# A change to a kernel

A Trainium2 kernel in raw Bass. Each change is traced through the code before it is run; then its result is given, and at the end why.

## The inputs

From the reference program:

~~~python
D_MODEL = 1024
BATCH = 1
SEQ = 1024
DEPTH = 1
MIX_WIDTH = D_MODEL
GLA_WIDTH = MIX_WIDTH // 2
GLA_HEADS = 4
GLA_DV = GLA_WIDTH // GLA_HEADS
GLA_DK = GLA_DV // 2
GLA_GATE_RANK = 16
GLA_GATE_NORMALIZER = 16.0
GLA_CHUNK = 64
SB_WIDTH = MIX_WIDTH - GLA_WIDTH
SB_HEAD_DIM = 64
SB_HEADS = SB_WIDTH // SB_HEAD_DIM
SB_BLOCK = 128
MEM_LEN = 256
MEM_HEADS = 4
MEM_HEAD_DIM = D_MODEL // MEM_HEADS
D_FF = -(-8 * D_MODEL // (3 * 256)) * 256
RMS_EPS = 1e-6
GLA_QK_W = GLA_HEADS * GLA_DK
GLA_V_W = GLA_HEADS * GLA_DV
IN_SIZES = (GLA_QK_W, GLA_QK_W, GLA_V_W, GLA_V_W, GLA_GATE_RANK, SB_WIDTH, SB_WIDTH, SB_WIDTH)
D_IN = sum(IN_SIZES)
kernel_name = "hybrid_gla_stickbreaking_memxattn_swiglu"
_drawn_inputs = setup_inputs
def setup_inputs(seed: int = 0) -> dict:
    key = jax.random.key(seed)
    ks = jax.random.split(key, 24)
    f32 = jnp.float32
    def w(k, shape, fan_in):
        return jax.random.normal(k, (DEPTH,) + shape, f32) * (fan_in ** -0.5)
    def gain(k, n):
        return 1.0 + 0.01 * jax.random.normal(k, (DEPTH, n), f32)
    return {
        "x": jax.random.normal(ks[0], (BATCH, SEQ, D_MODEL), f32),
        "mem": jax.random.normal(ks[1], (BATCH, MEM_LEN, D_MODEL), f32),
        "mix_norm_w": gain(ks[2], D_MODEL),
        "w_in": w(ks[3], (D_MODEL, D_IN), D_MODEL),
        "w_gk_up": w(ks[4], (GLA_GATE_RANK, GLA_QK_W), GLA_GATE_RANK),
        "b_gk": 0.1 * jax.random.normal(ks[5], (DEPTH, GLA_QK_W), f32),
        "gla_norm_w": gain(ks[6], GLA_DV),
        "sb_norm_w": gain(ks[7], SB_HEAD_DIM),
        "w_out": w(ks[8], (MIX_WIDTH, D_MODEL), MIX_WIDTH),
        "xattn_norm_w": gain(ks[9], D_MODEL),
        "mem_norm_w": gain(ks[10], D_MODEL),
        "w_mq": w(ks[11], (D_MODEL, D_MODEL), D_MODEL),
        "w_mkv": w(ks[12], (D_MODEL, 2 * D_MODEL), D_MODEL),
        "mq_norm_w": gain(ks[13], MEM_HEAD_DIM),
        "mk_norm_w": gain(ks[14], MEM_HEAD_DIM),
        "w_mo": w(ks[15], (D_MODEL, D_MODEL), D_MODEL),
        "ffn_norm_w": gain(ks[16], D_MODEL),
        "w_gate_up": w(ks[17], (D_MODEL, 2 * D_FF), D_MODEL),
        "w_down": w(ks[18], (D_FF, D_MODEL), D_FF),
    }
def setup_inputs(seed=0):
    import zlib
    import numpy as np
    out = dict(_drawn_inputs(seed))
    spreads = {}
    factors = {'mix_norm_w': 4.708,
     'b_gk': 3.433,
     'gla_norm_w': 8.0,
     'sb_norm_w': 8.0,
     'xattn_norm_w': 8.0,
     'mem_norm_w': 8.0,
     'mq_norm_w': 8.0,
     'mk_norm_w': 8.0,
     'ffn_norm_w': 8.0}
    for name, (base, spread) in spreads.items():
        noise = np.random.default_rng([zlib.crc32(name.encode()), seed]).standard_normal(out[name].shape)
        drawn = base * np.exp(spread * noise) if base else spread * noise
        out[name] = __import__('jax').numpy.asarray(drawn.astype(out[name].dtype))
    for name, factor in factors.items():
        out[name] = (out[name] * factor).astype(out[name].dtype)
    return out
~~~

## The kernel

This version passes the check below. Parts that the changes do not touch are left out, as marked.

~~~python
from contextlib import ExitStack
import concourse.bass as bass
from concourse import mybir
ACT = mybir.ActivationFunctionType
ALU = mybir.AluOpType
AX = mybir.AxisListType
F32 = mybir.dt.float32
F32R = mybir.dt.float32r
BF16 = mybir.dt.bfloat16
ds = bass.ds
P = 128
SEQ = 1024
D = 1024
KT = D // P
TT = SEQ // P
HALF = 512
PW = 256
MEM = 256
DFF = 2816
EPS = 1e-6
GH, GDK, GDV = 4, 64, 128
SBK = 32
NSB = P // SBK
GCLAMP = 38.0 * 16.0
NHEADS_SB = 8
MASKED = -1.0e30
LINEAR = 40.0
COL_QG, COL_KG, COL_VG, COL_GG, COL_GK, COL_QS, COL_KS, COL_VS = 0, 256, 512, 1024, 1536, 1552, 2064, 2576
PHASES = [
    ("h1", 16, 0, 16, 0), ("qkg", 8, 8, 0, 2), ("gk", 2, 2, 0, 1), ("gkpre", 4, 4, 0, 0),
    ("gv", 32, 32, 0, 4), ("gla", 0, 0, 0, 0), ("qks", 16, 16, 0, 4), ("vs", 16, 16, 0, 2),
    ("stick", 0, 0, 0, 0), ("mix", 16, 0, 16, 0), ("mem", 8, 0, 8, 0), ("wout", 32, 0, 32, 4),
    ("memkv", 16, 16, 0, 8), ("kt", 4, 4, 0, 0), ("h2", 16, 0, 16, 0), ("q", 20, 16, 4, 4),
    ("xatt", 0, 0, 0, 0), ("wmo", 32, 0, 32, 4), ("h3", 16, 0, 16, 0), ("ffn", 0, 0, 0, 0),
]
NCH = DFF // PW
def starts():
    at, g, a, d, w = {}, 0, 0, 0, 0
    for name, ng, na, nd, nw in PHASES:
        at[name] = (g, a, d, w)
        g, a, d, w = g + ng, a + na, d + nd, w + nw
    return at
AT = starts()
FFN_G, FFN_A, FFN_D, FFN_W = AT["ffn"]
def panel_ends():
    ends = []
    for name, ng, _, _, nw in PHASES:
        for n in range(nw):
            ends.append(AT[name][0] + ng // nw * (n + 1))
    return ends
PANEL_END = panel_ends()
MKV_W = AT["memkv"][3]
HI_ON_ACT = range(MKV_W, MKV_W + 10)
class Steps:
    def __init__(self, eng, sem):
        self.eng, self.sem, self.done, self.more = eng, sem, 0, 0
    def mark(self, ins):
        ins.then_inc(self.sem, 1)
        self.done += 1
    def settle(self):
        self.eng.wait_ge(self.sem, self.done + self.more)
    def enter(self, i, per, step=1):
        self.first, self.per, self.more = self.done, per, i * (per // step)
    def leave(self, iters):
        assert self.done - self.first == self.per, self.done - self.first
        self.done, self.more = self.first + self.per * iters, 0
def build(nc, x, mem, mix_norm_w, w_in, w_gk_up, b_gk, gla_norm_w, sb_norm_w, w_out,
# ... lines 68 to 72 left out
    def weight(w):
        return w.rearrange("l (k p) n -> p (l k) n", p=P)
# ... lines 75 to 84 left out
    with ExitStack() as ctx:
        BASE = 16512
        def at(name, kb, shape, dt=F32):
            return nc.alloc_sbuf_tensor_at(name, shape, dt, offset=BASE + int(kb * 1024))
        def sem(name):
            return ctx.enter_context(nc.semaphore(name))
# ... lines 91 to 93 left out
        LENT_RAW, LENT = 16, 56
        H = 72
        hhi = at("hhi", H, [P, KT, SEQ], F32R)
        hlo = at("hlo", H + 32, [P, KT, SEQ], F32R)
        M, X = 136, 168
        xres = at("xres", X, [P, TT, D])
# ... lines 100 to 102 left out
        C = 200
        ident = at("ident", C, [P, P])
        tri = at("tri", C + 0.5, [P, P])
        nones = at("nones", C + 1, [P, P])
        gmask = at("gmask", C + 1.5, [P, P])
        tri_r = at("tri_r", C + 2, [P, P], F32R)
        negm = at("negm", C + 2.5, [P, P])
        wgu16 = at("wgu16", C + 3, [16, 256])
# ... lines 111 to 122 left out
        kx = [at(f"kx{b}", M + 16 + 4 * b, [P, 2, NSB, P]) for b in range(2)]
        bsum = at("bsum", M + 24, [P, 2, SEQ])
        vg = at("vg", X, [P, TT, 512])
        qg = at("qg", X + 16, [P, 2, SEQ])
        kg = at("kg", X + 24, [P, 2, SEQ])
        gtmp = at("gtmp", M + 16, [P, 2, SEQ])
        lrt = at("lrt", LENT, [16, SEQ])
        qx = [at(f"qx{b}", LENT + 3 * b, [P, 3, 2, P]) for b in range(2)]
        at_sb = at("at_sb", LENT + 6, [P, 2, 2, P])
        kdt = at("kdt", LENT + 8, [P, 2 * P])
        state = at("state", LENT + 9, [P, 2, P])
        decay = [at(f"decay{b}", LENT + 10 + 0.125 * b, [P, 2]) for b in range(2)]
        gsq = at("gsq", LENT + 10.5, [P, 512])
        qs = at("qs", M + 16, [P, 4, SEQ])
        ks = at("ks", X, [P, 4, SEQ])
        vs = at("vs", X + 16, [P, TT, 512])
        os_ = at("os_", M + 16, [P, 4, TT, P])
        junk_os = at("junk_os", LENT, [P, 2, D])
        kst = [at(f"kst{r}", LENT + 4 * r, [P, SEQ], F32R) for r in range(2)]
        qst = [at(f"qst{r}", LENT + 8 + 4 * r, [P, SEQ], F32R) for r in range(2)]
        qlo = at("qlo", H + 60, [P, SEQ], F32R)
        el = at("el", H, [P, 6 * HALF])
        sphi = [at(f"sphi{b}", H + 12 + 4 * b, [P, SEQ], F32R) for b in range(2)]
        splo = [at(f"splo{b}", H + 20 + 4 * b, [P, SEQ], F32R) for b in range(2)]
        later = [at(f"later{b}", H + 28 + 4 * b, [P, SEQ]) for b in range(2)]
        att = [at(f"att{b}", H + 36 + 4 * b, [P, SEQ]) for b in range(2)]
        memx = at("memx", LENT_RAW, [P, 2, D])
        mhi = at("mhi", M + 16, [P, KT, MEM], F32R)
        mlo = at("mlo", M + 24, [P, KT, MEM], F32R)
        kraw = at("kraw", M, [P, 2, D])
        ksq = at("ksq", M + 8, [P, 8, PW])
        khat = at("khat", LENT, [P, KT, MEM])
        vmem = at("vmem", LENT + 8, [P, 2, D])
        qt = at("qt", M, [P, KT, SEQ])
        qsq = at("qsq", LENT_RAW, [P, 4, HALF])
        prob = at("prob", LENT_RAW, [P, 4, MEM])
        probt = at("probt", LENT_RAW + 4, [P, 8, P])
        fhi = at("fhi", M, [P, 2, SEQ], F32R)
        flo = at("flo", M + 8, [P, 2, SEQ], F32R)
        fgate = at("fgate", M + 16, [P, 4, HALF])
        fhid = at("fhid", M + 24, [P, 4, HALF])
        ps_all = ctx.enter_context(nc.psum_tensor("ps_all", [P, 8, HALF], F32))
        ps = [ps_all[:, b, :] for b in range(8)]
        raw_landed = [sem(f"raw_landed{s}") for s in range(3)]
        w_split = sem("w_split")
        x_landed = [sem(f"x_landed{n}") for n in range(2)]
        xr_landed = sem("xr_landed")
        small_landed = sem("small_landed")
        mem_landed = sem("mem_landed")
        out_landed = sem("out_landed")
        pe_groups, act_freed, dve_freed = sem("pe_groups"), sem("act_freed"), sem("dve_freed")
        consts_ready = sem("consts_ready")
        wcols_turned, wcols_ready = sem("wcols_turned"), sem("wcols_ready")
        rstd_ready, diag_ready, hi_ready = sem("rstd_ready"), sem("diag_ready"), sem("hi_ready")
        mem_scaled, w_hi = sem("mem_scaled"), sem("w_hi")
        act_step, dve_step, pool_step = sem("act_step"), sem("dve_step"), sem("pool_step")
        g_log = sem("g_log")
        g_x, g_e, g_m, g_t, g_a, g_at = (sem(n) for n in ("g_x", "g_e", "g_m", "g_t", "g_a", "g_at"))
        g_kd, g_o, g_kv, g_s, g_r, g_out = (sem(n) for n in ("g_kd", "g_o", "g_kv", "g_s", "g_r", "g_out"))
        st_kq, st_z, st_a, st_l, st_sp = (sem(n) for n in ("st_kq", "st_z", "st_a", "st_l", "st_sp"))
        st_hi, st_lo = sem("st_hi"), sem("st_lo")
        st_arg, st_att, st_av = (sem(n) for n in ("st_arg", "st_att", "st_av"))
        st_sq, st_ss, st_r, st_o = (sem(n) for n in ("st_sq", "st_ss", "st_r", "st_o"))
        kn_ready, q_copied, q_squared = sem("kn_ready"), sem("q_copied"), sem("q_squared")
        rq_ready = sem("rq_ready")
        c_s, c_nb, c_e, c_p, c_t, c_pt = (sem(n) for n in ("c_s", "c_nb", "c_e", "c_p", "c_t", "c_pt"))
        c_o, c_lo = sem("c_o"), sem("c_lo")
        f_hid, f_hi, f_lo = sem("f_hid"), sem("f_hi"), sem("f_lo")
        WC_MIX, WC_XA, WC_MEM, WC_FFN, WC_GLA, WC_SB, WC_MQ, WC_MK, WC_BGK = 0, 8, 16, 24, 32, 33, 34, 36, 38
        def key_tile(n):
            return 7 - n % 8
        def span(buf, n, a=None):
            a = key_tile(n) * P if a is None else a
            bank, shift = ((0, HALF), (1, HALF), (2, HALF), (3, HALF), (4, 0), (0, 0), (2, 0), (4, 0))[n % 8]
            return buf[:, bank * HALF + a - shift:bank * HALF + SEQ - shift]
        zb = ps_all[:, 0:6, :].rearrange("p b c -> p (b c)")
        class StickPair:
            def __init__(self, i, first=False, past=False):
                self.i, self.first, self.past = i, first, past
            def has(self, n):
                return not (self.first and n < 0) and not (self.past and n >= 0)
            def count(self, n):
                return self.i * 16 + n + 1
            def wait(self, eng, signal, n):
                if not (self.first and n < 0):
                    eng.wait_ge(signal, self.count(n))
            def pair(self, n):
                return self.i if n >= 0 else self.i - 1
        def stick(eng, step, counted=None, per=0):
            first = StickPair(0, first=True)
            for k in range(16):
                step(first, k)
            with eng.Fori(0, 3) as j:
                if counted:
                    counted.enter(j, per)
                for k in range(16):
                    step(StickPair(j + 1), k)
                if counted:
                    counted.leave(3)
            last = StickPair(4, past=True)
            for k in range(7):
                step(last, k)
        block = ctx.enter_context(nc.Block())
        @block.sync
        def _(sp):
            for hf in range(2):
                for t in range(4 * hf, 4 * hf + 4):
                    sp.dma_start(xres[:, t, :], x_t[:, t, :]).then_inc(x_landed[hf], 16)
                if hf == 0:
                    sp.wait_ge(consts_ready, 1)
                    rows = [(WC_MIX, mix_norm_w), (WC_XA, xattn_norm_w), (WC_MEM, mem_norm_w),
                            (WC_FFN, ffn_norm_w), (WC_GLA, gla_norm_w), (WC_MQ, mq_norm_w),
                            (WC_MK, mk_norm_w), (WC_BGK, b_gk)]
                    for r, w in rows:
                        n = w.shape[1] // P
                        sp.dma_start(wrows[r:r + n, :], w.rearrange("l (r c) -> (l r) c", c=P)).then_inc(small_landed, 16)
                    for j in range(2):
                        sp.dma_start(wrows[WC_SB:WC_SB + 1, 64 * j:64 * j + 64], sb_norm_w).then_inc(small_landed, 16)
                    sp.dma_start(wgu16[:, :], w_gk_up.rearrange("l r c -> (l r) c")).then_inc(small_landed, 16)
            for p, (view, col) in enumerate(panels):
                if p >= 2:
                    sp.wait_ge(w_split, p - 1)
                sp.dma_start(raw[p % 2][:], view[:, :, col:col + PW]).then_inc(raw_landed[p % 2], 16)
                if p == AT["wout"][3] + 1:
                    sp.wait_ge(st_o, NHEADS_SB)
                    for t in range(TT):
                        sp.dma_start(xres[:, t, :], x_t[:, t, :]).then_inc(xr_landed, 16)
                if p == AT["gv"][3]:
                    sp.wait_ge(pe_groups, AT["qkg"][0])
                    sp.dma_start(memx[:], mem_t).then_inc(mem_landed, 16)
            def load_gate(slot, c):
                sp.dma_start(raw[slot][:], wgu_v[:, :, ds(c * PW, PW)]).then_inc(raw_landed[slot], 16)
            def load_up(slot, c):
                sp.dma_start(raw[slot][:], wgu_v[:, :, ds(c * PW + DFF, PW)]).then_inc(raw_landed[slot], 16)
            def load_down(slot, c):
                dst = raw[slot][:].rearrange("p (k a) n -> p k (a n)", k=2)
                sp.dma_start(dst, wdn_v[:, ds(c * 2, 2), :]).then_inc(raw_landed[slot], 16)
            sp.wait_ge(w_split, FFN_W)
# ... lines 261 to 277 left out
        def _(pool):
            st = Steps(pool, pool_step)
            for t, v in ((ident, 0.0), (tri, -1.0), (nones, -1.0), (gmask, 1.0), (negm, MASKED), (ones1, 1.0)):
                st.mark(pool.memset(t[:], v))
            st.mark(pool.memset(wrows[:], 0.0))
            st.settle()
            def tri_select(t, op, base, mult, step, fill):
                return pool.affine_select(out=t[:], in_=t[:], compare_op=op, fill=fill, base=base,
                                          pattern=[[step, P]], channel_multiplier=mult)
# ... lines 287 to 289 left out
            st.mark(tri_select(negm, ALU.is_ge, 0, 1, -1, 0.0))
            st.settle()
            st.mark(pool.tensor_copy(tri_r[:], tri[:]))
            st.mark(pool.tensor_copy(ident_b[:], ident[:]))
            pool.tensor_copy(negm_b[:], negm[:]).then_inc(consts_ready, 1)
            def tick():
                st.mark(pool.tensor_tensor(ptick[0:1], ones1[0:1, 0:1], ones1[0:1, 0:1], ALU.mult))
            def settled():
                st.settle()
                tick()
            def stage(i, r):
# ... lines 301 to 311 left out
                if isinstance(i, int) and r == 0:
                    pool.wait_ge(act_freed, AT["stick"][1])
                pool.tensor_tensor(qlo[own], qq, qst[r][own].bitcast(F32), ALU.subtract).then_inc(st_kq, 1)
                pool.wait_ge(st_kq, i * 2 + r + 1)
                tick()
            def stage_stick():
# ... lines 318 to 322 left out
                with pool.Fori(0, 3) as j:
                    st.enter(j, 20)
                    for r in range(2):
                        st.settle()
                        pool.wait_ge(st_z, j * 16 + 8 * r + 8)
                        tick()
                        stage(j + 1, r)
                    st.leave(3)
                st.settle()
            def split(slot):
                tick()
                st.mark(pool.tensor_copy(whi[slot][:], raw[slot][:]))
                st.settle()
                low(slot)
            def low(slot):
                pool.tensor_tensor(wlo[slot][:], raw[slot][:], whi[slot][:].bitcast(F32),
                                   ALU.subtract).then_inc(w_split, 1)
# ... lines 340 to 373 left out
        def _(pe):
            def phase(name):
                _, a, d, _ = AT[name]
                if a:
                    pe.wait_ge(act_freed, a)
                if d:
                    pe.wait_ge(dve_freed, d)
            def prep(name, src, diag_base):
                d0 = AT[name][2]
                for hf in range(2):
                    if diag_base is not None:
                        pe.wait_ge(diag_ready, diag_base + hf + 1)
                    for k in range(KT):
                        g = hf * KT + k
                        if g >= 8:
                            pe.wait_ge(dve_freed, d0 + g - 7)
                        for n in range(4):
                            dst = ps[g % 8][:, n * P:(n + 1) * P]
                            if diag_base is None:
                                ins = pe.transpose(dst, src(4 * hf + n, k), ident[:])
                            else:
                                ins = pe.matmul(dst, src(4 * hf + n, k), diag[:, 4 * hf + n, :], start=True, stop=True)
                        ins.then_inc(pe_groups, 1)
            def three(dst, s_hi, s_lo, m_hi, m_lo, first, last):
                pe.matmul(dst, s_hi, m_hi, start=first, stop=False)
                pe.matmul(dst, s_lo, m_hi, start=False, stop=False)
                return pe.matmul(dst, s_hi, m_lo, start=False, stop=last)
            def feature_panel(slot, bank0, tiles=2, wait_free=None):
                for j in range(tiles):
# ... lines 403 to 411 left out
            def token_panel(slot, bank0, a_hi, a_lo, tiles, wait_free=None):
                for t in range(tiles):
                    if wait_free is not None:
                        wait_free(t)
                    for k in range(KT):
                        ins = three(ps[bank0 + t][:, 0:PW], a_hi[:, k, t * P:(t + 1) * P], a_lo[:, k, t * P:(t + 1) * P],
                                    whi[slot][:, k, :], wlo[slot][:, k, :], k == 0, k == KT - 1)
                    ins.then_inc(pe_groups, 1)
            def feature_phase(name):
                _, a0, _, w0 = AT[name]
                n = [nw for nm, _, _, _, nw in PHASES if nm == name][0]
                phase(name)
                with pe.Fori(0, n // 2) as i:
                    for j in range(2):
                        pe.wait_ge(w_split, i * 2 + w0 + j + 1)
                        feature_panel((w0 + j) % 2, 4 * j, wait_free=lambda g: pe.wait_ge(act_freed, i * 8 + a0 + 4 * j + g - 7))
            def token_phase(name, freed, f0):
                w0 = AT[name][3]
                n = [nw for nm, _, _, _, nw in PHASES if nm == name][0]
                phase(name)
                with pe.Fori(0, n // 2) as i:
                    for j in range(2):
                        pe.wait_ge(w_split, i * 2 + w0 + j + 1)
                        token_panel((w0 + j) % 2, 0, hhi, hlo, TT,
                                    wait_free=lambda t: pe.wait_ge(freed, i * 16 + f0 + 8 * j + t - 7))
# ... lines 437 to 448 left out
            for pr in range(2):
                for hf in range(2):
                    pe.matmul(ps[2 * pr + hf], wgu16[:, pr * P:(pr + 1) * P], lrt[:, hf * HALF:(hf + 1) * HALF],
                              start=True, stop=True).then_inc(pe_groups, 1)
            token_phase("gv", act_freed, AT["gv"][1])
            phase("gla")
            def gla_scores(c, b):
                pe.wait_ge(g_m, c + 1)
                for pr in range(2):
                    ins = pe.transpose(ps[2][:, pr * P:(pr + 1) * P], qx[b][:, 2, pr, :], ident[:])
                ins.then_inc(g_t, 1)
                for pr in range(2):
                    for r in range(2):
                        rows = slice(64 * r, 64 * r + 64)
                        for s in range(NSB):
                            ins = pe.matmul(ps[r][:, pr * P + s * SBK:pr * P + (s + 1) * SBK], kx[b][rows, pr, s, :],
                                            qx[b][rows, 0, pr, s * SBK:(s + 1) * SBK], start=True, stop=True)
                ins.then_inc(g_a, 1)
            def gla_outputs(c, b):
                pe.wait_ge(g_at, c + 1)
                pe.wait_ge(g_s, c + 1)
                for h in range(GH):
                    pr, r = h // 2, h % 2
                    dst = ps[5 + r][:, pr * GDV:(pr + 1) * GDV]
                    pe.matmul(dst, at_sb[:, r, pr, :], vg[:, ds(c, 1), h * GDV:(h + 1) * GDV],
                              start=(pr == 0), stop=False, skip_group_check=True)
                    rows = slice(64 * r, 64 * r + 64)
                    ins = pe.matmul(dst, qx[b][rows, 1, pr, :], state[rows, pr, :],
                                    start=False, stop=True, skip_group_check=True)
                ins.then_inc(g_o, 1)
                pe.wait_ge(g_kd, c + 1)
                for pr in range(2):
                    ins = pe.matmul(ps[3 + pr][:, 0:2 * GDV], kdt[:, pr * P:(pr + 1) * P],
                                    vg[:, ds(c, 1), pr * 2 * GDV:(pr + 1) * 2 * GDV], start=True, stop=True)
                ins.then_inc(g_kv, 1)
            def gla_turn(c, b, more):
                gla_outputs(c, b)
                if more:
                    gla_scores(c + 1, 1 - b)
            gla_scores(0, 0)
            with pe.Fori(0, TT - 2, 2) as c:
                gla_turn(c, 0, True)
                gla_turn(c + 1, 1, True)
            gla_turn(TT - 2, 0, True)
            gla_turn(TT - 1, 1, False)
            pe.wait_ge(g_out, TT)
            feature_phase("qks")
            token_phase("vs", act_freed, AT["vs"][1])
            phase("stick")
            def pieces(c0):
                return [(c0, HALF), (HALF, SEQ)] if c0 < HALF else [(c0, SEQ)]
            def scores(sp, n):
                r, s = n // 8, key_tile(n)
                sp.wait(pe, st_att, n - 3)
                if n % 8 == 0:
                    pe.wait_ge(st_kq, sp.i * 2 + r + 1)
                own = slice(64 * r, 64 * r + 64)
                tile = slice(s * P, (s + 1) * P)
                for a, b in pieces(s * P):
                    dst = span(zb, n, a)[:, 0:b - a]
                    pe.matmul(dst, kst[r][:, tile], qst[r][:, a:b], start=True, stop=False, skip_group_check=True)
                    pe.matmul(dst, kst[r][own, tile], qlo[own, a:b], start=False, stop=False, skip_group_check=True)
                ins = pe.matmul(span(zb, n)[:, 0:P], ident_b[:], negm_b[:], start=False, stop=False, skip_group_check=True)
                ins.then_inc(st_z, 1)
            def exponent(sp, n):
                s = key_tile(n)
                sp.wait(pe, st_lo, n)
                if s < 7:
                    for a, b in pieces((s + 1) * P):
                        pe.matmul(span(zb, n, a)[:, 0:b - a], nones[:], later[(n - 1) % 2][:, a:b],
                                  start=False, stop=False, skip_group_check=True)
                for a, b in pieces(s * P):
                    dst = span(zb, n, a)[:, 0:b - a]
                    pe.matmul(dst, tri_r[:], sphi[n % 2][:, a:b], start=False, stop=False, skip_group_check=True)
                    ins = pe.matmul(dst, tri_r[:], splo[n % 2][:, a:b], start=False, stop=True, skip_group_check=True)
                ins.then_inc(st_arg, 1)
            def values(sp, n):
                r, s = n % 16 // 8, key_tile(n)
                sp.wait(pe, st_att, n)
                if n % 8 == 0 and not sp.first:
                    pe.wait_ge(st_o, sp.i * 2 - 1 + r)
                for t in range(s, TT):
                    ins = pe.matmul(ps[6 + r][:, t * 64:(t + 1) * 64], att[n % 2][:, t * P:(t + 1) * P],
                                    vs[:, s, ds(sp.pair(n) * P + 64 * r, 64)],
                                    start=(s == 7), stop=(s == 0), skip_group_check=True)
                ins.then_inc(st_av, 1)
            def stick_step(sp, k):
                if sp.has(k - 3):
                    exponent(sp, k - 3)
                if sp.has(k - 4):
                    values(sp, k - 4)
                if sp.has(k):
                    scores(sp, k)
            stick(pe, stick_step)
            pe.wait_ge(st_o, NHEADS_SB)
            phase("mix")
            prep("mix", lambda t, k: gout[:, t, k * P:(k + 1) * P] if k < 4 else os_[:, k - 4, t, :], None)
            phase("mem")
            pe.wait_ge(mem_scaled, 1)
            for k in range(KT):
                for n in range(2):
                    ins = pe.transpose(ps[k][:, n * P:(n + 1) * P], memx[:, n, k * P:(k + 1) * P], ident[:])
                ins.then_inc(pe_groups, 1)
            token_phase("wout", dve_freed, AT["wout"][2])
            phase("memkv")
            w0, a0 = AT["memkv"][3], AT["memkv"][1]
            with pe.Fori(0, 4) as i:
                for j in range(2):
                    pe.wait_ge(w_split, i * 2 + w0 + j + 1)
                    token_panel((w0 + j) % 2, 2 * j, mhi, mlo, 2, wait_free=lambda t: pe.wait_ge(act_freed, i * 4 + a0 + 2 * j + t - 3))
            phase("kt")
            pe.wait_ge(kn_ready, 1)
            for q in range(4):
                for k in range(2):
                    for n in range(2):
                        c = 2 * q + k
                        ins = pe.transpose(ps[q][:, k * MEM + n * P:k * MEM + (n + 1) * P], kraw[:, n, c * P:(c + 1) * P], ident[:])
                ins.then_inc(pe_groups, 1)
            phase("h2")
            prep("h2", lambda t, k: xres[:, t, k * P:(k + 1) * P], 2)
            phase("q")
            w0, a0, d0 = AT["q"][3], AT["q"][1], AT["q"][2]
            with pe.Fori(0, 2) as i:
                for j in range(2):
                    pe.wait_ge(w_split, i * 2 + w0 + j + 1)
                    feature_panel((w0 + j) % 2, 0, wait_free=lambda g: pe.wait_ge(act_freed, i * 8 + a0 + 4 * j + g - 3))
                    pe.wait_ge(q_squared, i * 8 + 4 * j + 4)
                    pe.wait_ge(dve_freed, i * 2 + d0 + j)
                    for t in range(TT):
                        for f in range(2):
                            ins = pe.matmul(ps[4][:, t:t + 1], qsq[:, 2 * f + t // 4, (t % 4) * P:(t % 4 + 1) * P], ones1[:, 0:1],
                                            start=(f == 0), stop=(f == 1))
                    ins.then_inc(pe_groups, 1)
            phase("xatt")
            def mscores(t):
                if t >= 2:
                    pe.wait_ge(c_e, t - 1)
                b = 2 * (t % 2)
                for h in range(4):
                    for f in range(2):
                        ins = pe.matmul(ps[b + h // 2][:, (h % 2) * MEM:(h % 2 + 1) * MEM], qt[:, 2 * h + f, t * P:(t + 1) * P],
                                        khat[:, 2 * h + f, :], start=(f == 0), stop=(f == 1))
                ins.then_inc(c_s, 1)
            def mturn(t):
                pe.wait_ge(c_p, t + 1)
                if t >= 1:
                    pe.wait_ge(c_pt, t)
                for h in range(4):
                    for n in range(2):
                        q = 2 * h + n
                        ins = pe.transpose(ps[4 + q // 4][:, (q % 4) * P:(q % 4 + 1) * P], prob[:, h, n * P:(n + 1) * P], ident[:])
                ins.then_inc(c_t, 1)
            def mvalues(t):
                pe.wait_ge(c_pt, t + 1)
                if t >= 1:
                    pe.wait_ge(c_lo, t)
                for k in range(KT):
                    for n in range(2):
                        ins = pe.matmul(ps[6 + k // 4][:, (k % 4) * P:(k % 4 + 1) * P], vmem[:, n, k * P:(k + 1) * P],
                                        probt[:, 2 * (k // 2) + n, :], start=(n == 0), stop=(n == 1))
                ins.then_inc(c_o, 1)
# ... lines 610 to 645 left out
                def down_free(g):
                    if 4 <= g < 8:
                        pe.wait_ge(act_freed, i * 4 + FFN_A + 4 + g - 3)
                    elif g >= 8:
                        pe.wait_ge(dve_freed, i * 16 + FFN_D + g - 7)
# ... lines 651 to 658 left out
        def _(act):
            st = Steps(act, act_step)
            def stats(srcs, junk, base, n, scale, ready):
                for j, s in enumerate(srcs):
                    st.mark(act.activation(junk(j), s, ACT.Square, accum_out=ssq[:, base + j:base + j + 1]))
                st.settle()
                inverse_root(base, n, scale, ready)
            def inverse_root(base, n, scale, ready):
                st.mark(act.activation(lnv[:, base:base + n], ssq[:, base:base + n], ACT.Ln, bias=EPS, scale=scale))
                st.settle()
                act.activation(rstd[:, base:base + n], lnv[:, base:base + n], ACT.Exp, scale=-0.5).then_inc(ready, 1)
            def token_stats(hf, junk):
                stats([xres[:, 4 * hf + n, :] for n in range(4)], lambda j: junk[:, 4 * hf + j, :], 4 * hf, 4, 1.0 / D, rstd_ready)
            def prep(name, col, dst=hhi, cols=HALF, halves=2, k_col=None):
                g0 = AT[name][0]
                for hf in range(halves):
                    for k in range(KT):
                        g = hf * KT + k
                        act.wait_ge(pe_groups, g0 + g + 1)
                        wc = k_col(k) if k_col else col + k
                        act.activation(dst[:, k, hf * cols:(hf + 1) * cols], ps[g % 8][:, 0:cols], ACT.Identity,
                                       scale=wcols[:, wc:wc + 1]).then_inc(hi_ready, 1)
# ... lines 681 to 701 left out
            st.mark(act.activation(gtmp[:], bsum[:], ACT.Abs))
            st.settle()
            st.mark(act.activation(gtmp[:], gtmp[:], ACT.Exp, scale=-1.0))
            st.settle()
            act.activation(gtmp[:], gtmp[:], ACT.Ln, bias=1.0).then_inc(g_log, 1)
            g0 = AT["gv"][0]
# ... lines 708 to 713 left out
            def gla_exps(c, b):
                act.wait_ge(g_x, c + 1)
                act.activation(kx[b][:], kx[b][:], ACT.Exp, scale=1.0 / 16)
                act.activation(qx[b][:, 0:3:2], qx[b][:, 0:3:2], ACT.Exp, scale=1.0 / 16)
                act.activation(qx[b][:, 1], bsum[:, :, ds(c * P, P)], ACT.Exp, scale=1.0 / 16)
                act.activation(decay[b][:], bsum[:, :, ds(c * P + P - 1, 1)].rearrange("p a b -> p (a b)"), ACT.Exp,
                               scale=1.0 / 16).then_inc(g_e, 1)
            def gla_kdt(c):
                act.wait_ge(g_t, c + 1)
                act.activation(kdt[:], ps[2][:, 0:2 * P], ACT.Copy).then_inc(g_kd, 1)
            def gla_turn(c, b, more):
                if more:
                    gla_exps(c + 1, 1 - b)
                act.wait_ge(g_o, c + 1)
                stats([ps[5 + h % 2][:, h // 2 * GDV:(h // 2 + 1) * GDV] for h in range(GH)],
                      lambda j: gsq[:, j * GDV:(j + 1) * GDV], 0, GH, 1.0 / GDV, g_r)
                if more:
                    gla_kdt(c + 1)
            gla_exps(0, 0)
            gla_kdt(0)
            with act.Fori(0, TT - 2, 2) as c:
                st.enter(c, 10, 2)
                gla_turn(c, 0, True)
                gla_turn(c + 1, 1, True)
                st.leave((TT - 2) // 2)
            gla_turn(TT - 2, 0, True)
            gla_turn(TT - 1, 1, False)
            act.wait_ge(g_out, TT)
            act.wait_ge(mem_landed, 16)
# ... lines 743 to 754 left out
            def high_part(sp, n):
                sp.wait(act, st_arg, n - 2)
                sp.wait(act, st_sp, n)
                act.activation(sphi[n % 2][:, key_tile(n) * P:SEQ], span(el, n), ACT.Identity).then_inc(st_hi, 1)
            def weights(sp, n):
                sp.wait(act, st_av, n - 2)
                sp.wait(act, st_arg, n)
                act.activation(att[n % 2][:, key_tile(n) * P:SEQ], span(zb, n), ACT.Exp).then_inc(st_att, 1)
            def head_view(sp, n, r):
                return os_[:, ds(sp.pair(n), 1), :, 64 * r:64 * r + 64].rearrange("p a t d -> p (a t) d")
            def head_squares(sp, n, r):
                sp.wait(act, st_av, n)
                act.activation(head_view(sp, n, r), ps[6 + r].rearrange("p (t d) -> p t d", d=64), ACT.Square).then_inc(st_sq, 1)
            def head_rstd(heads):
                act.wait_ge(st_ss, heads)
                inverse_root(8, 8, 1.0 / 64, st_r)
            def stick_step(sp, k):
                if sp.has(k - 1):
                    high_part(sp, k - 1)
                if sp.has(k):
                    sp.wait(act, st_a, k)
                    st.mark(act.activation(span(el, k), span(el, k), ACT.Exp))
                if sp.has(k - 2):
                    weights(sp, k - 2)
                if sp.has(k):
                    st.settle()
                    act.activation(span(el, k), span(el, k), ACT.Ln, bias=1.0).then_inc(st_l, 1)
                if k in (4, 12) and sp.has(k - 5):
                    head_squares(sp, k - 5, 0 if k == 12 else 1)
                if k in (5, 13) and sp.has(k - 6):
                    head_rstd(sp.i * 2 + (1 if k == 13 else 0))
            stick(act, stick_step, st, 16 + 2)
            prep("mix", 0, k_col=lambda k: WC_GLA if k < 4 else WC_SB)
            prep("mem", WC_MEM, dst=mhi, cols=MEM, halves=1)
            def high(n, i=None):
                p = MKV_W + n
                landed = 16 * (p // 2 + 1)
                act.wait_ge(raw_landed[p % 2], landed if i is None else i * 16 + landed)
                act.activation(whi[p % 2][:], raw[p % 2][:], ACT.Identity).then_inc(w_hi, 1)
# ... lines 794 to 828 left out
            def mout(t):
                act.wait_ge(c_o, t + 1)
                for n in range(2):
                    act.activation(hhi[:, 4 * n:4 * n + 4, t * P:(t + 1) * P], ps[6 + n].rearrange("p (k c) -> p k c", k=4),
                                   ACT.Identity).then_inc(hi_ready, 1)
# ... lines 834 to 852 left out
            def gates(first):
                for g in range(4):
                    act.wait_ge(pe_groups, first + g + 1)
                    act.activation(fgate[:, g, :], ps[g], ACT.Silu).then_inc(act_freed, 1)
            def hidden_hi(first):
                for g in range(4):
                    act.wait_ge(f_hid, first + g + 1)
                    act.activation(fhi[:, g // 2, (g % 2) * HALF:(g % 2 + 1) * HALF], fhid[:, g, :], ACT.Copy).then_inc(f_hi, 1)
# ... lines 861 to 867 left out
        def _(dve):
            st = Steps(dve, dve_step)
            def prep(name, col, hi0, hi=hhi, lo=hlo, cols=HALF, halves=2, k_col=None):
                for hf in range(halves):
                    for k in range(KT):
                        g = hf * KT + k
                        dve.wait_ge(hi_ready, hi0 + g + 1)
                        wc = k_col(k) if k_col else col + k
                        c = slice(hf * cols, (hf + 1) * cols)
                        dve.scalar_tensor_tensor(out=lo[:, k, c], in0=ps[g % 8][:, 0:cols], scalar=wcols[:, wc:wc + 1],
                                                 in1=hi[:, k, c].bitcast(F32), op0=ALU.mult,
                                                 op1=ALU.subtract).then_inc(dve_freed, 1)
            def diagonals(ready0):
                for hf in range(2):
                    dve.wait_ge(rstd_ready, ready0 + hf + 1)
                    for t in range(4 * hf, 4 * hf + 4):
                        ins = dve.tensor_scalar(diag[:, t, :], ident[:], rstd[:, t:t + 1], None, ALU.mult)
                    ins.then_inc(diag_ready, 1)
            def add_panels(name):
                g0 = AT[name][0]
                with dve.Fori(0, 4) as i:
                    for t in range(TT):
                        dve.wait_ge(pe_groups, i * 8 + g0 + t + 1)
                        acc = xres[:, t, ds(i * PW, PW)]
                        dve.tensor_tensor(acc, ps[t][:, 0:PW], acc, ALU.add).then_inc(dve_freed, 1)
            dve.wait_ge(consts_ready, 1)
            diagonals(0)
# ... lines 895 to 898 left out
            for pr in range(2):
                st.mark(dve.scalar_tensor_tensor(out=gtmp[:, pr, :], in0=bsum[:, pr, :], scalar=0.0, in1=gtmp[:, pr, :],
                                                 op0=ALU.min, op1=ALU.subtract))
            st.settle()
            for pr in range(2):
                for c in range(TT):
                    cc = slice(c * P, (c + 1) * P)
                    st.mark(dve.tensor_tensor_scan(out=bsum[:, pr, cc], data0=gtmp[:, pr, cc], data1=gtmp[:, pr, cc],
                                                   initial=0.0, op0=ALU.add, op1=ALU.bypass))
            st.settle()
            dve.wait_ge(consts_ready, 1)
            def gla_exponents(c, b):
# ... lines 911 to 918 left out
                st.mark(dve.tensor_tensor(qx[b][:, 2], last.to_broadcast([P, 2, P]), bt, ALU.subtract))
                st.settle()
                dve.tensor_scalar(kx[b][:], kx[b][:], GCLAMP, None, ALU.min)
                dve.tensor_scalar(qx[b][:, 0], qx[b][:, 0], GCLAMP, None, ALU.min).then_inc(g_x, 1)
            def gla_decayed(c, b):
                dve.wait_ge(g_e, c + 1)
                kc, qc = kg[:, :, ds(c * P, P)], qg[:, :, ds(c * P, P)]
                dve.tensor_tensor(kx[b][:], kx[b][:], kc.unsqueeze(2).to_broadcast([P, 2, NSB, P]), ALU.mult)
                dve.tensor_tensor(qx[b][:, 0:2], qx[b][:, 0:2], qc.unsqueeze(1).to_broadcast([P, 2, 2, P]), ALU.mult)
                dve.tensor_tensor(qx[b][:, 2], qx[b][:, 2], kc, ALU.mult).then_inc(g_m, 1)
            def gla_turn(c, b, more):
                if more:
                    gla_exponents(c + 1, 1 - b)
                dve.wait_ge(g_a, c + 1)
                for r in range(2):
                    ins = dve.tensor_tensor(at_sb[:, r], ps[r][:, 0:2 * P].rearrange("p (a i) -> p a i", a=2),
                                            gmask[:].unsqueeze(1).to_broadcast([P, 2, P]), ALU.mult)
                ins.then_inc(g_at, 1)
                if more:
                    gla_decayed(c + 1, 1 - b)
                dve.wait_ge(g_kv, c + 1)
                for pr in range(2):
                    for r in range(2):
                        rows = slice(64 * r, 64 * r + 64)
                        ins = dve.scalar_tensor_tensor(out=state[rows, pr, :], in0=state[rows, pr, :],
                                                       scalar=decay[b][rows, pr:pr + 1],
                                                       in1=ps[3 + pr][rows, r * GDV:(r + 1) * GDV],
                                                       op0=ALU.mult, op1=ALU.add)
                ins.then_inc(g_s, 1)
                dve.wait_ge(g_r, c + 1)
                for h in range(GH):
                    g = gout[:, ds(c, 1), h * GDV:(h + 1) * GDV]
                    ins = dve.scalar_tensor_tensor(out=g, in0=ps[5 + h % 2][:, h // 2 * GDV:(h // 2 + 1) * GDV].unsqueeze(1),
                                                   scalar=rstd[:, h:h + 1], in1=g, op0=ALU.mult, op1=ALU.mult)
                ins.then_inc(g_out, 1)
            gla_exponents(0, 0)
            gla_decayed(0, 0)
            with dve.Fori(0, TT - 2, 2) as c:
                st.enter(c, 6, 2)
                gla_turn(c, 0, True)
                gla_turn(c + 1, 1, True)
                st.leave((TT - 2) // 2)
            gla_turn(TT - 2, 0, True)
            gla_turn(TT - 1, 1, False)
            dve.wait_ge(rstd_ready, 3)
            for n in range(2):
                ins = dve.tensor_scalar(memx[:, n, :], memx[:, n, :], rstd[:, 16 + n:17 + n], None, ALU.mult)
            ins.then_inc(mem_scaled, 1)
            def bounded(sp, n):
                sp.wait(dve, st_z, n)
                dve.tensor_scalar(span(el, n), span(zb, n), LINEAR, None, ALU.min).then_inc(st_a, 1)
            def softplus(sp, n):
                sp.wait(dve, st_l, n)
                dve.tensor_tensor(span(el, n), span(zb, n), span(el, n), ALU.max).then_inc(st_sp, 1)
            def low_part(sp, n):
                c = slice(key_tile(n) * P, SEQ)
                sp.wait(dve, st_arg, n - 2)
                sp.wait(dve, st_hi, n)
                dve.tensor_tensor(splo[n % 2][:, c], span(el, n), sphi[n % 2][:, c].bitcast(F32),
                                  ALU.subtract).then_inc(st_lo, 1)
            def sum_later(sp, n):
                c0 = key_tile(n) * P
                sp.wait(dve, st_arg, n - 1)
                if n % 8 > 0:
                    st.mark(dve.tensor_tensor(later[n % 2][:, c0 + P:SEQ], later[(n - 1) % 2][:, c0 + P:SEQ],
                                              span(el, n, c0 + P), ALU.add))
                st.mark(dve.tensor_copy(later[n % 2][:, c0:c0 + P], span(el, n)[:, 0:P]))
                st.settle()
            def head_sums(sp, n, r, heads):
                dve.wait_ge(st_sq, heads)
                squares = os_[:, ds(sp.pair(n), 1), :, 64 * r:64 * r + 64].rearrange("p a t d -> p (a t) d")
                dve.tensor_reduce(ssq[:, 8:16], squares, AX.X, ALU.add).then_inc(st_ss, 1)
            def head_out(sp, n, r, heads):
                dve.wait_ge(st_r, heads)
                dst = os_[:, ds(sp.pair(n), 1), :, 64 * r:64 * r + 64].rearrange("p a t d -> p (a t) d")
                dve.tensor_tensor(dst, ps[6 + r].rearrange("p (t d) -> p t d", d=64),
                                  rstd[:, 8:16].unsqueeze(2).to_broadcast([P, TT, 64]), ALU.mult).then_inc(st_o, 1)
            def stick_step(sp, k):
                if sp.has(k - 1):
                    softplus(sp, k - 1)
                if sp.has(k):
                    bounded(sp, k)
                if sp.has(k - 1):
                    low_part(sp, k - 1)
                    if (k - 1) % 8 < 7:
                        sum_later(sp, k - 1)
                r = 0 if k > 8 else 1
                heads = sp.i * 2 + 1 - r
                if k in (5, 13) and sp.has(k - 6):
                    head_sums(sp, k - 6, r, heads)
                if k in (6, 14) and sp.has(k - 7):
                    head_out(sp, k - 7, r, heads)
            stick(dve, stick_step, st, 26)
            hi_n = 16
            hi_n = 16
            prep("mix", 0, hi_n, k_col=lambda k: WC_GLA if k < 4 else WC_SB)
            hi_n += 16
            prep("mem", WC_MEM, hi_n, hi=mhi, lo=mlo, cols=MEM, halves=1)
            hi_n += 8
            dve.wait_ge(xr_landed, 16 * TT)
            add_panels("wout")
            diagonals(3)
            st.mark(dve.tensor_tensor(kcomb[:], wcols[:, WC_MQ:WC_MQ + 2], wcols[:, WC_MK:WC_MK + 2], ALU.mult))
            st.settle()
            st.mark(dve.tensor_scalar(kcomb[:], kcomb[:], 1.0 / 16, None, ALU.mult))
            st.settle()
            dve.wait_ge(rstd_ready, 6)
            for n in range(2):
                for h in range(4):
                    kk = kraw[:, n, h * PW:(h + 1) * PW]
                    ins = dve.tensor_scalar(kk, kk, rstd[:, 8 + 4 * n + h:9 + 4 * n + h], None, ALU.mult)
            ins.then_inc(kn_ready, 1)
            prep("h2", WC_XA, hi_n)
            hi_n += 16
            with dve.Fori(0, 4) as i:
                for j in range(4):
                    dve.wait_ge(act_freed, i * 4 + AT["q"][1] + j + 1)
                    if j == 0:
                        dve.wait_ge(pe_groups, i * 5 + AT["q"][0])
                    qq = qt[:, ds(i * 2 + j // 2, 1), (j % 2) * HALF:(j % 2 + 1) * HALF]
                    dve.tensor_tensor(qsq[:, j:j + 1, :], qq, qq, ALU.mult).then_inc(q_squared, 1)
                dve.wait_ge(pe_groups, i * 5 + AT["q"][0] + 5)
                dve.tensor_copy(ssq[:, ds(i * 8, 8)], ps[4][:, 0:8]).then_inc(dve_freed, 1)
            dve.wait_ge(rq_ready, 1)
            rq = rstd[:].rearrange("p (h t) -> p h t", t=8)
            def maxima(t):
                dve.wait_ge(c_s, t + 1)
                if t >= 1:
                    dve.wait_ge(c_e, t)
                b = 2 * (t % 2)
                st.mark(dve.tensor_reduce(mxs[:, 0:4], ps_all[:, b:b + 2, :].rearrange("p b (h m) -> p (b h) m", h=2),
                                          AX.X, ALU.max))
                st.settle()
                dve.scalar_tensor_tensor(out=mxs[:, 4:8], in0=mxs[:, 0:4], scalar=-1.0, in1=rq[:, :, t],
                                         op0=ALU.mult, op1=ALU.mult).then_inc(c_nb, 1)
            def mlow(t):
                for n in range(2):
                    dve.wait_ge(hi_ready, hi_n + 2 * t + n + 1)
                    tk = slice(t * P, (t + 1) * P)
                    ins = dve.tensor_tensor(hlo[:, 4 * n:4 * n + 4, tk], ps[6 + n].rearrange("p (k c) -> p k c", k=4),
                                            hhi[:, 4 * n:4 * n + 4, tk].bitcast(F32), ALU.subtract)
                ins.then_inc(c_lo, 1)
            maxima(0)
            for t in range(TT):
                dve.wait_ge(c_e, t + 1)
                st.mark(dve.reciprocal(mxs[:, 12:16], mxs[:, 8:12]))
                st.settle()
                dve.tensor_tensor(prob[:], prob[:], mxs[:, 12:16].unsqueeze(2).to_broadcast([P, 4, MEM]), ALU.mult).then_inc(c_p, 1)
                if t + 1 < TT:
# ... lines 1068 to 1075 left out
            def hidden(first_group, act_first, n_first):
                for g in range(4):
                    dve.wait_ge(pe_groups, first_group + g + 1)
                    dve.wait_ge(act_freed, act_first + g + 1)
                    dve.tensor_tensor(fhid[:, g, :], ps[4 + g], fgate[:, g, :], ALU.mult).then_inc(f_hid, 1)
                for g in range(4):
                    dve.wait_ge(f_hi, n_first + g + 1)
                    c = slice((g % 2) * HALF, (g % 2 + 1) * HALF)
                    dve.tensor_tensor(flo[:, g // 2, c], fhid[:, g, :], fhi[:, g // 2, c].bitcast(F32),
                                      ALU.subtract).then_inc(f_lo, 1)
            def add_down(first_group):
                for g in range(16):
                    t, cc = g // 2, g % 2
                    dve.wait_ge(pe_groups, first_group + g + 1)
                    acc = xres[:, t, cc * HALF:(cc + 1) * HALF]
                    dve.tensor_tensor(acc, ps[(4 + g) % 8], acc, ALU.add).then_inc(dve_freed, 1)
            hidden(FFN_G + 4, FFN_A, 0)
            with dve.Fori(0, NCH - 1) as i:
# ... lines 1094 to 1096 left out
_INS = ["x", "mem", "mix_norm_w", "w_in", "w_gk_up", "b_gk", "gla_norm_w", "sb_norm_w", "w_out",
        "xattn_norm_w", "mem_norm_w", "w_mq", "w_mkv", "mq_norm_w", "mk_norm_w", "w_mo",
        "ffn_norm_w", "w_gate_up", "w_down"]
def kernel(**inputs):
    import numpy as np
    import concourse.bacc as bacc
    from concourse.bass_utils import run_bass_kernel_spmd
    nc = bacc.Bacc("TRN2", target_bir_lowering=False, num_devices=1)
    arrays, args = {}, []
    for name in _INS:
        a = np.ascontiguousarray(inputs[name])
        arrays[f"in_{name}"] = a
        args.append(nc.dram_tensor(f"in_{name}", a.shape, mybir.dt.from_np(a.dtype), kind="ExternalInput").ap())
    out = nc.dram_tensor("out_0", (1, SEQ, D), F32, kind="ExternalOutput").ap()
# ... lines 1111 to 1114 left out
~~~

## The check

Each version is built for the chip and then run in the instruction-level simulator with its race detector on. The run must end, and the outputs must be finite and agree with the reference within bounds. A version can fail by a data race, a semaphore race, a deadlock, NaN or inf, wrong values, a read of memory that it has not written, or a refusal by the build. The simulator fills memory that was never written with NaN and refuses most reads of bytes that still belong to an earlier tile. The race detector takes semaphore waits and drains, with what follows from them, as order. Queue order serves between TensorE's matmuls and transposes, except in the row-tile case below; on another engine it does not order a compute instruction's write after an earlier compute instruction's read, whatever the distance. It also counts as data races, when nothing orders them, two engines on one PSUM bank and 32-partition quadrant, reads included; two matmuls from different row tiles of one tiling mode into one bank and quadrant; and two Pool instructions in which different Q7 cores both read or both write the same 16 partitions, the cores being counted from each operand's start partition. A wait on an engine's compute instruction covers its earlier compute instructions. Most reads of SBUF or PSUM bytes last written under another tensor's name are refused, padding included.

## Change 1, to the kernel above

~~~diff
--- before.py
+++ after.py
@@ -180,7 +180,7 @@
         g_x, g_e, g_m, g_t, g_a, g_at = (sem(n) for n in ("g_x", "g_e", "g_m", "g_t", "g_a", "g_at"))
         g_kd, g_o, g_kv, g_s, g_r, g_out = (sem(n) for n in ("g_kd", "g_o", "g_kv", "g_s", "g_r", "g_out"))
         st_kq, st_z, st_a, st_l, st_sp = (sem(n) for n in ("st_kq", "st_z", "st_a", "st_l", "st_sp"))
-        st_hi, st_lo = sem("st_hi"), sem("st_lo")
+        st_hi, st_lo, st_later = sem("st_hi"), sem("st_lo"), sem("st_later")
         st_arg, st_att, st_av = (sem(n) for n in ("st_arg", "st_att", "st_av"))
         st_sq, st_ss, st_r, st_o = (sem(n) for n in ("st_sq", "st_ss", "st_r", "st_o"))
         kn_ready, q_copied, q_squared = sem("kn_ready"), sem("q_copied"), sem("q_squared")
@@ -206,6 +206,9 @@
             def wait(self, eng, signal, n):
                 if not (self.first and n < 0):
                     eng.wait_ge(signal, self.count(n))
+            def wait_later(self, eng, n):
+                n16 = n % 16
+                eng.wait_ge(st_later, self.pair(n) * 14 + n16 // 8 * 7 + n16 % 8 + 1)
             def pair(self, n):
                 return self.i if n >= 0 else self.i - 1
         def stick(eng, step, counted=None, per=0):
@@ -510,13 +513,16 @@
                     pe.matmul(dst, kst[r][own, tile], qlo[own, a:b], start=False, stop=False, skip_group_check=True)
                 ins = pe.matmul(span(zb, n)[:, 0:P], ident_b[:], negm_b[:], start=False, stop=False, skip_group_check=True)
                 ins.then_inc(st_z, 1)
+            def exponent_later(sp, n):
+                s = key_tile(n)
+                if s < 7:
+                    sp.wait_later(pe, n - 1)
+                    for a, b in pieces((s + 1) * P):
+                        pe.matmul(span(zb, n, a)[:, 0:b - a], nones[:], later[(n - 1) % 2][:, a:b],
+                                  start=False, stop=False, skip_group_check=True)
             def exponent(sp, n):
                 s = key_tile(n)
                 sp.wait(pe, st_lo, n)
-                if s < 7:
-                    for a, b in pieces((s + 1) * P):
-                        pe.matmul(span(zb, n, a)[:, 0:b - a], nones[:], later[(n - 1) % 2][:, a:b],
-                                  start=False, stop=False, skip_group_check=True)
                 for a, b in pieces(s * P):
                     dst = span(zb, n, a)[:, 0:b - a]
                     pe.matmul(dst, tri_r[:], sphi[n % 2][:, a:b], start=False, stop=False, skip_group_check=True)
@@ -537,6 +543,8 @@
                     exponent(sp, k - 3)
                 if sp.has(k - 4):
                     values(sp, k - 4)
+                if sp.has(k - 2):
+                    exponent_later(sp, k - 2)
                 if sp.has(k):
                     scores(sp, k)
             stick(pe, stick_step)
@@ -979,11 +987,14 @@
             def sum_later(sp, n):
                 c0 = key_tile(n) * P
                 sp.wait(dve, st_arg, n - 1)
+                ins = dve.tensor_copy(later[n % 2][:, c0:c0 + P], span(el, n)[:, 0:P])
                 if n % 8 > 0:
-                    st.mark(dve.tensor_tensor(later[n % 2][:, c0 + P:SEQ], later[(n - 1) % 2][:, c0 + P:SEQ],
-                                              span(el, n, c0 + P), ALU.add))
-                st.mark(dve.tensor_copy(later[n % 2][:, c0:c0 + P], span(el, n)[:, 0:P]))
-                st.settle()
+                    st.mark(ins)
+                    st.settle()
+                    sp.wait_later(dve, n - 1)
+                    ins = dve.tensor_tensor(later[n % 2][:, c0 + P:SEQ], later[(n - 1) % 2][:, c0 + P:SEQ],
+                                            span(el, n, c0 + P), ALU.add)
+                ins.then_inc(st_later, 1)
             def head_sums(sp, n, r, heads):
                 dve.wait_ge(st_sq, heads)
                 squares = os_[:, ds(sp.pair(n), 1), :, 64 * r:64 * r + 64].rearrange("p a t d -> p (a t) d")
@@ -1008,7 +1019,7 @@
                     head_sums(sp, k - 6, r, heads)
                 if k in (6, 14) and sp.has(k - 7):
                     head_out(sp, k - 7, r, heads)
-            stick(dve, stick_step, st, 26)
+            stick(dve, stick_step, st, 12)
             hi_n = 16
             hi_n = 16
             prep("mix", 0, hi_n, k_col=lambda k: WC_GLA if k < 4 else WC_SB)
~~~

### Trace

1. The diff, hunk by hunk.
 - A semaphore `st_later` is added.
 - `StickPair.wait_later(eng, n)` waits on `st_later` for `pair(n)*14 + n16//8*7 + n16%8 + 1`.
 - The `nones` x `later[(n-1)%2]` matmuls leave `exponent` for a new `exponent_later`, which writes PSUM `span(zb, n)`.
 - PE `stick_step` calls `exponent_later(sp, k - 2)` after `values(k - 4)` and before `scores(k)`.
 - DVE `sum_later` does the copy first, then the add; the last of them increments `st_later`, and the closing `settle` is gone.
 - The DVE Steps count changes from 26 to 12.

2. Do the `st_later` numbers match the increments? `sum_later(n)` runs with n = k-1 where `(k - 1) % 8 < 7`. For k = 0..15, n = 0..6 and 8..14, one increment each, so 14 per pair. In pair 0, n=0 gives 1, n=6 gives 7, n=8 gives 0+7+0+1 = 8, n=14 gives 14. In pair 1, n=0 gives 15. `exponent_later` calls `wait_later(n-1)` only when s < 7, so n%8 is 1..7 and n-1 is in the same head. For n=-1 (k=1 of a later pair), n-1=-2, `n16`=14, pair i-1: (i-1)*14 + 14, the last of the former pair. In the tail, i=4 and n=-2 at k=0: n-1=-3, `n16`=13, 3*14+13 = 55; n=-1 gives 56 = 4*14. The counts agree, all on one engine in order.

3. Does 12 fit `st.leave`? Marks remain only where `n % 8 > 0`: n = 1..6 and 9..14, which is 12. The first pass outside the loop also marks 12, and `enter`/`leave` use `per` = 12 for three trips. The constant is right. `st_later` is one more semaphore of the 256 on the core, of which some are reserved.

4. Is the new order within `sum_later` sound? The copy writes `later[n%2]` columns c0..c0+P from `el`. The former add, of n-1, read `later[n%2]` from c0(n-1)+P = c0+2P on, which is disjoint. PE reads of `later[n%2]` belong to `exponent_later(n-1)`, issued before `exponent(n-1)`, and `sp.wait(dve, st_arg, n - 1)` covers it. The add reads `later[(n-1)%2]`, whose last writes are covered by `wait_later(dve, n - 1)`. The value of `el` came from `softplus(n)`; `low_part(n)` waits on `st_hi`, which ACT gives after `st_sp(n)`. This closes.

5. With the final settle gone, can a later write of `el` overtake the add's read? n=1 reads el bank 1; bank 1 is next written by `bounded(5)` at step 5, and `sum_later(2)` at step 3 has already waited on `st_later` of n=1. n=5 (banks 0-1) is followed by `bounded(8)`; `sum_later(6)` at step 7 waits for it. n=6 has no following sum before n=8: `exponent_later(7)` at PE step 9 waits for it, `scores(9)` follows on the same queue, and `bounded(9)` waits on that `st_z`, all before `bounded(10)` writes bank 2. These close.

6. Can the moved wait deadlock? `sum_later(n)` at DVE step n+1 needs `st_arg(n-1)`, from PE step n+2, where `exponent(n-1)` comes before `exponent_later(n)`. Up to `exponent_later(n)`, PE step n+2 needs `st_lo(n-1)` and `st_later(n-1)`, both of DVE step n, plus older `st_att` and, at a head's first tile, `st_o`. No cycle appears.

7. Which waits left with the removed block? Before, the `nones` matmuls stood after `sp.wait(pe, st_lo, n)`. `st_lo(n)` comes from `low_part(n)`, which DVE runs after `softplus(n)`. `softplus` contains `dve.tensor_tensor(span(el, n), span(zb, n), span(el, n), ALU.max)`, a DVE read of the PSUM tile the matmuls alter. So that wait covered two things: the sum in `later` and the last DVE read of the raw scores. The new wait is `st_later(n-1)` only. Does it also cover `softplus(n)`?
 DVE step k runs `softplus(k-1)`, `bounded(k)`, `low_part(k-1)`, `sum_later(k-1)`. Hence `sum_later(n-1)` is in step n, after `bounded(n)`, while `softplus(n)` is in step n+1. The read of `bounded(n)` is covered by the wait, that of `softplus(n)` is not.

8. First trip, n=1. PE step 3: `exponent(0)` waits `st_lo` >= 1; `values(-1)` is skipped; `exponent_later(1)` waits `st_later` >= 1, then writes `span(zb, 1)`: key_tile 6, bank 1, columns from 896 - 512 = 384 of that bank for a = 896. DVE has passed `sum_later(0)` in its step 1. `softplus(1)`, in DVE step 2, reads `span(zb, 1)` from column 768 on, bank 1 columns 256 to 511, after `st_l` >= 2. Overlap: bank 1 columns 384 to 511, all 128 partitions.

9. Does another wait close it? PE before that point: `scores(0..2)` wait only on `st_kq` for head 0; `exponent(0)` needs only `st_lo(0)`. In a middle trip, n=4 at PE step 6: `exponent(3)` waits `st_lo(3)`, DVE step 4; `values(2)` and `scores(5)` wait `st_att(2)`. ACT step 4 issues `weights(2)` before the `Ln` that gives `st_l(4)`, so `st_att(2)` says nothing of `softplus(4)`. In the reverse direction `softplus(n)` waits only `st_l(n)`, which follows from `st_a(n)` and ACT work and does not depend on PE's `exponent_later(n)`. Neither access is ordered with the other. For n=-1 in the tail, `scores` is absent and `exponent(-2)` waits `st_lo(-2)`, again short of `softplus(-1)`.

10. Would the values expose it as well? `nones` is -1 and `later` sums softplus values, so the early matmul lowers the scores. `el` holds log(1+exp(min(z,40))), which exceeds z below 40, so a lowered z in the max alters almost nothing there. The numbers may survive. The access itself is still a PE write against a DVE read of one bank and all quadrants, which the Trainium skill's PSUM page names as a collision the chip neither arbitrates nor stalls, asking for semaphore guards by bank and quadrant.

11. Remaining places. `exponent_later(n)` accumulates with start=False after `scores(n)` on the same PE queue, two steps earlier, with no other start on that bank in between (`scores(n+1)` uses another span for n=1: bank 2). ACT reads `zb` only in `weights`, after `st_arg(n)`, which covers both matmul groups.

12. Weighing: the counts, the `later` hand-over and progress hold. The fault is the lost `st_lo(n)` guard: the `nones` matmuls write `span(zb, n)` with nothing ordering them against `softplus(n)`, from n=1 on, on every schedule as a missing order. Wrong values would come after it and are doubtful. The forecast is a data race on PSUM.

Verdict before the run: it fails with a data race (chance of passing: 4 in 100).

### Result

The version failed with a data race.

~~~text
PsumBankConflict: PSUM bank conflict (core 0): DVE READ(ps_all) and the earlier PE WRITE(ps_all) both use PSUM bank 1, partitions 0-31, and nothing orders them: the earlier instruction is PE instruction #2081 and engine DVE is only synchronized with PE instructions through #2075.
Prior Instruction I-2320 :  PE Matmult wait:S[st_later]>=1 out=[dt.float32@ps_all_set+896:[[4096, 128], [1, 128]]] in=[dt.float32@later0_114_set+896:[[1024, 128], [1, 128]], dt.float32@nones_66_set:[[128, 128], [1, 128]]] start_tensor_calc=False stop_tensor_calc=False tile_size=(128, 128) tile_position=(0, 0) 
Current Instruction I-7322 : DVE TensorTensor wait:S[st_l]>=2 out=[dt.float32@el_109_set+768:[[3072, 128], [1, 256]]] in=[dt.float32@ps_all_set+768:[[4096, 128], [1, 256]], dt.float32@el_109_set+768:[[3072, 128], [1, 256]]] op=AluOpType.max  update:S[st_sp]++1
~~~

## Trying a fix

Steps 7 to 9 found this fault. The earlier PE Matmult writes `ps_all` from 896 behind `st_later` >= 1: `exponent_later(1)`. The current DVE TensorTensor reads it from 768 behind `st_l` >= 2: `softplus(1)`. One repair is to make PE wait for `st_sp` of n.

~~~diff
--- before.py
+++ after.py
@@ -517,4 +517,5 @@
                 s = key_tile(n)
                 if s < 7:
+                    sp.wait(pe, st_sp, n)
                     sp.wait_later(pe, n - 1)
                     for a, b in pieces((s + 1) * P):
~~~

`softplus(n)` is the last DVE read of `span(zb, n)`, and it gives `st_sp` count n, so every early `nones` matmul now follows it. The new risk is a deadlock: PE step n+2 waits on the first act of DVE step n+1, which needs only `st_l(n)` and, before it, `st_arg(n-2)` from PE step n+1. No cycle appears, and the Steps counts are unchanged. A hidden fault in the `el` or `later` hand-over remains possible but unlikely. Chance of passing: 90 in 100.

The patched version passed the check.

The run confirms that waiting for `st_sp` orders the matmul after `softplus(n)`, and that the version ends with values in bounds; it was not run on a chip. The patch cures the fault, giving up the overlap of that matmul with `softplus(n)`. The forecast's "needs only `st_l(n)`" is too narrow: the DVE work before it also waits on `st_z(n)` and `st_hi(n-1)`, and in the steps with `head_sums` or `head_out` on `st_sq` or `st_r`, none of them needing PE step n+2.

## Why change 1 failed

The deciding rule is on the Trainium skill's PSUM page: two engines may not use one bank and quadrant unordered, reads included. Before the change, `sp.wait(pe, st_lo, n)` protected these lines, since `low_part(n)` follows `softplus(n)` on DVE. That page reports `PSUM_COLLISION`, with colliding reads returning wrong data, so a chip whose timing overlaps the two is harmed (not run).

The trace in hindsight. The forecast was right, by the real cause. Steps 7 to 9 decided it, and they hold. Recounted: 14 increments and 12 marks per pair, pair 0 ending at 14, the tail wait 56, bank 1 columns 384 to 511 against 256 to 511; all hold. No deciding step rested on left-out lines. The first result settles the missing order at n=1. Step 10's doubt about the numbers stays open: that run stopped at the conflict, and the patched version no longer has the early matmul. Steps 2 to 6 fit the patched version's pass, which ran to the end with the counts and the `later` hand-over unchanged and one wait more.

To carry over. When a matmul into PSUM is moved ahead of a wait, list every access by another engine to that bank and its quadrants which the old wait covered, not only the producer of the matmul's operands, and check that the new wait, or another one, still orders the matmul against each of them.
